# A change to a kernel

A Trainium2 kernel in Tile. Each change is traced through the code before it is run; then its result is given, and at the end why.

## The reference

~~~python
import math
import jax
import jax.numpy as jnp
from jax import lax
import numpy as np
D_MODEL = 2048
BATCH = 1
SEQ = 256
DEPTH = 1
DIFF_WIDTH = D_MODEL // 2
SB_WIDTH = D_MODEL - DIFF_WIDTH
DIFF_QK_DIM = 64
DIFF_V_DIM = 2 * DIFF_QK_DIM
DIFF_HEADS = DIFF_WIDTH // DIFF_V_DIM
SB_HEAD_DIM = 128
SB_HEADS = SB_WIDTH // SB_HEAD_DIM
D_FF = 4 * D_MODEL
ROPE_THETA = 500000.0
ROPE_FRACTION_DEN = 4
BLOCK_Q = 128
NORM_EPS = 1e-6
NEG_INF = -1e30
PROJ_SPLITS = (
    2 * DIFF_HEADS * DIFF_QK_DIM,
    2 * DIFF_HEADS * DIFF_QK_DIM,
    DIFF_HEADS * DIFF_V_DIM,
    SB_HEADS * SB_HEAD_DIM,
    SB_HEADS * SB_HEAD_DIM,
    SB_HEADS * SB_HEAD_DIM,
)
PROJ_WIDTH = sum(PROJ_SPLITS)
kernel_name = "hymba_diff_stickbreaking_hybrid"
def rmsnorm(x, g):
    xf = x.astype(jnp.float32)
    y = xf * lax.rsqrt(jnp.mean(jnp.square(xf), axis=-1, keepdims=True) + NORM_EPS)
    return (y * g.astype(jnp.float32)).astype(x.dtype)
def partial_rotary(x, pos):
    d = x.shape[-1]
    rot = d // ROPE_FRACTION_DEN
    half = rot // 2
    inv_freq = ROPE_THETA ** (-jnp.arange(0, rot, 2, dtype=jnp.float32) / rot)
    ang = pos.astype(jnp.float32)[:, None] * inv_freq[None, :]
    cos = jnp.cos(ang)[None, :, None, :]
    sin = jnp.sin(ang)[None, :, None, :]
    xr = x[..., :rot].astype(jnp.float32)
    x1, x2 = xr[..., :half], xr[..., half:]
    rotated = jnp.concatenate([x1 * cos - x2 * sin, x2 * cos + x1 * sin], axis=-1)
    return jnp.concatenate([rotated.astype(x.dtype), x[..., rot:]], axis=-1)
def to_blocks(a):
    b, s = a.shape[0], a.shape[1]
    return jnp.swapaxes(a.reshape(b, s // BLOCK_Q, BLOCK_Q, *a.shape[2:]), 0, 1)
def from_blocks(a):
    a = jnp.swapaxes(a, 0, 1)
    return a.reshape(a.shape[0], a.shape[1] * a.shape[2], *a.shape[3:])
def differential_attention(q1, q2, k1, k2, v, lam):
    s_len = q1.shape[1]
    key_pos = jnp.arange(s_len)
    scale = DIFF_QK_DIM ** -0.5
    def block(args):
        qb1, qb2, qpos = args
        causal = key_pos[None, :] <= qpos[:, None]
        def probs(qb, k):
            sc = jnp.einsum("bqhd,bkhd->bhqk", qb, k,
                            preferred_element_type=jnp.float32) * scale
            return jax.nn.softmax(jnp.where(causal, sc, NEG_INF), axis=-1)
        w = probs(qb1, k1) - lam * probs(qb2, k2)
        return jnp.einsum("bhqk,bkhd->bqhd", w.astype(v.dtype), v)
    qpos = jnp.arange(s_len).reshape(-1, BLOCK_Q)
    out = lax.map(block, (to_blocks(q1), to_blocks(q2), qpos))
    return from_blocks(out)
def stick_breaking_attention(q, k, v):
    s_len = q.shape[1]
    key_pos = jnp.arange(s_len)
    scale = SB_HEAD_DIM ** -0.5
    def block(args):
        qb, qpos = args
        strict = key_pos[None, :] < qpos[:, None]
        z = jnp.einsum("bqhd,bkhd->bhqk", qb, k,
                       preferred_element_type=jnp.float32) * scale
        log_beta = jax.nn.log_sigmoid(z)
        log_one_minus = jnp.where(strict, jax.nn.log_sigmoid(-z), 0.0)
        log_stick = lax.cumsum(log_one_minus, axis=3, reverse=True) - log_one_minus
        a = jnp.where(strict, jnp.exp(log_beta + log_stick), 0.0)
        return jnp.einsum("bhqk,bkhd->bqhd", a.astype(v.dtype), v)
    qpos = jnp.arange(s_len).reshape(-1, BLOCK_Q)
    out = lax.map(block, (to_blocks(q), qpos))
    return from_blocks(out)
def setup_inputs(seed: int = 0) -> dict:
    key = jax.random.key(seed)
    ks = jax.random.split(key, 16)
    f32 = jnp.float32
    def normal(k, shape, scale):
        return jax.random.normal(k, shape, f32) * scale
    return {
        "x": normal(ks[0], (BATCH, SEQ, D_MODEL), 1.0),
        "ln1": 1.0 + normal(ks[1], (DEPTH, D_MODEL), 0.02),
        "w_in": normal(ks[2], (DEPTH, D_MODEL, PROJ_WIDTH), D_MODEL ** -0.5),
        "lambda_q1": normal(ks[3], (DEPTH, DIFF_QK_DIM), 0.1),
        "lambda_k1": normal(ks[4], (DEPTH, DIFF_QK_DIM), 0.1),
        "lambda_q2": normal(ks[5], (DEPTH, DIFF_QK_DIM), 0.1),
        "lambda_k2": normal(ks[6], (DEPTH, DIFF_QK_DIM), 0.1),
        "diff_head_norm": 1.0 + normal(ks[7], (DEPTH, DIFF_V_DIM), 0.02),
        "sb_head_norm": 1.0 + normal(ks[8], (DEPTH, SB_HEAD_DIM), 0.02),
        "w_out": normal(ks[9], (DEPTH, DIFF_WIDTH + SB_WIDTH, D_MODEL), (DIFF_WIDTH + SB_WIDTH) ** -0.5),
        "ln2": 1.0 + normal(ks[10], (DEPTH, D_MODEL), 0.02),
        "w_mlp_in": normal(ks[11], (DEPTH, D_MODEL, D_FF), D_MODEL ** -0.5),
        "w_mlp_out": normal(ks[12], (DEPTH, D_FF, D_MODEL), 0.2 * D_FF ** -0.5),
        "ln_f": 1.0 + normal(ks[13], (D_MODEL,), 0.02),
    }
def reference(x, ln1, w_in, lambda_q1, lambda_k1, lambda_q2, lambda_k2,
              diff_head_norm, sb_head_norm, w_out, ln2, w_mlp_in, w_mlp_out, ln_f):
    b, s_len, _ = x.shape
    pos = jnp.arange(s_len)
    split_points = list(np.cumsum(PROJ_SPLITS)[:-1])
    for l in range(DEPTH):
        lam_init = 0.8 - 0.6 * math.exp(-0.3 * l)
        h = rmsnorm(x, ln1[l])
        proj = h @ w_in[l]
        dq, dk, dv, sq, sk, sv = jnp.split(proj, split_points, axis=-1)
        dq = dq.reshape(b, s_len, DIFF_HEADS, 2, DIFF_QK_DIM)
        dk = dk.reshape(b, s_len, DIFF_HEADS, 2, DIFF_QK_DIM)
        q1 = partial_rotary(dq[..., 0, :], pos)
        q2 = partial_rotary(dq[..., 1, :], pos)
        k1 = partial_rotary(dk[..., 0, :], pos)
        k2 = partial_rotary(dk[..., 1, :], pos)
        dv = dv.reshape(b, s_len, DIFF_HEADS, DIFF_V_DIM)
        lam = (jnp.exp(jnp.sum(lambda_q1[l].astype(jnp.float32) * lambda_k1[l].astype(jnp.float32)))
               - jnp.exp(jnp.sum(lambda_q2[l].astype(jnp.float32) * lambda_k2[l].astype(jnp.float32)))
               + lam_init)
        diff_out = differential_attention(q1, q2, k1, k2, dv, lam)
        diff_out = rmsnorm(diff_out, diff_head_norm[l]) * (1.0 - lam_init)
        sq = sq.reshape(b, s_len, SB_HEADS, SB_HEAD_DIM)
        sk = sk.reshape(b, s_len, SB_HEADS, SB_HEAD_DIM)
        sv = sv.reshape(b, s_len, SB_HEADS, SB_HEAD_DIM)
        sb_out = rmsnorm(stick_breaking_attention(sq, sk, sv), sb_head_norm[l])
        mixed = jnp.concatenate([diff_out.reshape(b, s_len, DIFF_WIDTH),
                                 sb_out.reshape(b, s_len, SB_WIDTH)], axis=-1)
        x = x + mixed @ w_out[l]
        h = rmsnorm(x, ln2[l])
        x = x + jnp.square(jax.nn.relu(h @ w_mlp_in[l])) @ w_mlp_out[l]
    return rmsnorm(x, ln_f)
_first_inputs = setup_inputs
def setup_inputs(seed=0):
    import zlib
    import numpy as np
    out = dict(_first_inputs(seed))
    spreads = {}
    factors = {'ln1': 2.785,
     'lambda_q1': 4.798,
     'lambda_k1': 3.482,
     'lambda_q2': 8.0,
     'diff_head_norm': 6.236,
     'sb_head_norm': 5.155,
     'ln2': 8.0,
     'ln_f': 2.775}
    for name, (base, spread) in spreads.items():
        noise = np.random.default_rng([zlib.crc32(name.encode()), seed]).standard_normal(out[name].shape)
        drawn = base * np.exp(spread * noise) if base else spread * noise
        out[name] = jnp.asarray(drawn.astype(out[name].dtype))
    for name, factor in factors.items():
        out[name] = (out[name] * factor).astype(out[name].dtype)
    return out
_narrow_inputs = setup_inputs
def setup_inputs(seed=0):
    out = dict(_narrow_inputs(seed))
    wider = {'lambda_q2': 12.0, 'diff_head_norm': 3.85, 'sb_head_norm': 3.8, 'ln_f': 3.12}
    for name, times in wider.items():
        mean = out[name].mean()
        out[name] = (mean + times * (out[name] - mean)).astype(out[name].dtype)
    return out
_drawn_inputs = setup_inputs
def setup_inputs(seed=0):
    import zlib
    import numpy as np
    out = dict(_drawn_inputs(seed))
    spreads = {}
    factors = {'lambda_q2': 6.33}
    for name, (base, spread) in spreads.items():
        noise = np.random.default_rng([zlib.crc32(name.encode()), seed]).standard_normal(out[name].shape)
        drawn = base * np.exp(spread * noise) if base else spread * noise
        out[name] = jnp.asarray(drawn.astype(out[name].dtype))
    for name, factor in factors.items():
        out[name] = (out[name] * factor).astype(out[name].dtype)
    return out
~~~

## The kernel

This version passes the check below. Parts that the changes do not touch are left out, as marked.

~~~python
import math
from collections import deque
from contextlib import ExitStack
import concourse.bass as bass
import concourse.tile as tile
from concourse import mybir
from concourse.masks import make_identity
from concourse._compat import with_exitstack
F32 = mybir.dt.float32
F32R = mybir.dt.float32r
BF16 = mybir.dt.bfloat16
AF = mybir.ActivationFunctionType
ALU = mybir.AluOpType
AX = mybir.AxisListType
PSUM = bass.MemoryType.PSUM
P = 128
S = 256
D = 2048
DFF = 4 * D
NT = S // P
KT = D // P
NB = 512
CK = 4
HK = 2
HG = 4
EPS = 1e-6
NEG = -1e30
BIG = 3.0e38
LAM_INIT = 0.8 - 0.6 * math.exp(-0.3 * 0)
# ... lines 30 to 52 left out
):
    nc = tc.nc
    nc.scalar.preload_act_table_set("natural_log_exp_and_others")
    cpool = ctx.enter_context(tc.tile_pool(name="cpool", bufs=1))
    wpool = ctx.enter_context(tc.tile_pool(name="wpool", bufs=W_BUFS))
    spool = ctx.enter_context(tc.tile_pool(name="spool", bufs=S_BUFS))
    apool = ctx.enter_context(tc.tile_pool(name="apool", bufs=16))
# ... lines 60 to 79 stand in the diff
    nc.gpsimd.memset(negtri, -1.0)
    nc.gpsimd.affine_select(out=negtri, in_=negtri, compare_op=ALU.is_ge, fill=0.0,
                            base=0, pattern=[[-1, P]], channel_multiplier=1)
# ... lines 83 to 99 stand in the diff
        vc = tiny.tile([P, n], F32, tag=f"vc{n}", name=f"vc_{name}")
        nc.vector.tensor_scalar_min(vc, v, BIG)
        lv = tiny.tile([P, n], F32, tag=f"lv{n}", name=f"lv_{name}")
        nc.scalar.activation(lv, vc, AF.Ln)
        r0 = tiny.tile([P, n], F32, tag=f"r0{n}", name=f"r0_{name}")
        nc.scalar.activation(r0, lv, AF.Exp, scale=-0.5)
        a = tiny.tile([P, n], F32, tag=f"a{n}", name=f"a_{name}")
        nc.vector.scalar_tensor_tensor(a, vc, -0.5, r0, op0=ALU.mult, op1=ALU.mult)
        nc.vector.tensor_tensor(a, a, r0, op=ALU.mult)
        nc.vector.scalar_tensor_tensor(a, a, 1.5, r0, op0=ALU.add, op1=ALU.mult)
        nc.vector.scalar_tensor_tensor(r, v, BIG, a, op0=ALU.is_le, op1=ALU.mult)
# ... lines 111 to 125 left out
    chunks = []
    def add_chunk(view, products, after=None, pools=None):
        c = len(chunks)
        chunks.append(view)
        nh = CK // HK
        for h in range(nh):
            jobs.append((c, h, products, after if h == nh - 1 else None, pools))
    wt = {}
    sp = {}
    state = {"dma": 0, "conv": 0, "job": 0}
    def issue_dma():
# ... lines 137 to 149 stand in the diff
        i = state["conv"]
        if i >= len(jobs):
            return
        c, h, _, _, pools = jobs[i]
        state["conv"] += 1
        if c is None:
            return
# ... lines 157 to 165 stand in the diff
            issue_dma()
    side = deque()
    hooks = {}
    def tick(n=2):
        for task in list(side)[:n]:
            try:
                next(task)
            except StopIteration:
                side.remove(task)
# ... lines 175 to 187 left out
    def products_acc(get_acc, act, k0, first, last):
        def f(h, wh, wl):
            acc = get_acc()
            for j in range(HK):
                kt = k0 + h * HK + j
                a = act(kt)
                for t in range(NT):
                    st = slice(t * P, (t + 1) * P)
                    s0 = first and h == 0 and j == 0
# ... lines 197 to 203 stand in the diff
    def act_xs(kt):
        return xs[kt // HK][:, kt % HK]
    def act_mix(kt):
        return mixT[kt // HK][:, kt % HK]
    ps_acc = ctx.enter_context(tc.tile_pool(name="ps_acc", bufs=4, space=PSUM))
    ps_tp = ctx.enter_context(tc.tile_pool(name="ps_tp", bufs=1, space=PSUM))
    attn = ExitStack()
# ... lines 211 to 231 stand in the diff
                for j in range(HK):
                    kt = p2 * HK + j
                    for t in range(NT):
# ... lines 235 to 241 stand in the diff
    def x_norm():
        for nb in range(4):
            for t in range(NT):
                sumsq(ss1[:, t, nb:nb + 1], xt[nb][:, t, :], f"x{nb}{t}")
        ss1t = tiny.tile([P, NT], F32, tag="sst", name="ss1t")
# ... lines 247 to 285 stand in the diff
                    nc.tensor.transpose(tp[:, hh * S + t * P:hh * S + (t + 1) * P],
                                        src[:, t, h * P:(h + 1) * P], ident)
            yield
            nc.vector.tensor_copy(dst[:, hp * 2:hp * 2 + 2, :],
                                  tp.rearrange("p (h s) -> p h s", h=2))
        grp[kind] = dst
    def finish_pair(o, g, kt2, name):
        ov = o.rearrange("p (g c) -> p g c", c=P)
        sq = ap_.tile([P, 4, P], F32, tag="sq", name=f"sq_{name}", bufs=1)
        nc.scalar.activation(sq, ov, AF.Square)
        ss = tiny.tile([P, 4], F32, tag="hss", name=f"hss_{name}")
# ... lines 297 to 303 stand in the diff
        for i in range(4):
            nc.tensor.transpose(tp[:, i * P:(i + 1) * P], on[:, i, :], ident)
        yield
        mixT[kt2] = apool.tile([P, HK, 2, S], F32R, tag="act", name=f"mixT{kt2}")
        split_pair(mixT[kt2], tp, g, False)
    def diff_task(gi):
        while f"dk{gi}" not in grp:
            yield
        qT, kT, v = grp[f"dq{gi}"], grp[f"dk{gi}"], grp[f"dv{gi}", "src"]
        for h in range(HG):
            nm = f"d{gi}{h}"
            sc = ps_sc.tile([P, 2, 512], F32, tag="sc", name=f"sc_{nm}")
            for m in range(2):
                dm = slice(m * 64, (m + 1) * 64)
                nc.tensor.matmul(sc[:, m, P:3 * P], identb, dmask, start=True, stop=False,
                                 skip_group_check=True)
                nc.tensor.matmul(sc[:, m, 0:S], qT[dm, h, P:S], kT[dm, h, 0:S],
                                 start=False, stop=False, skip_group_check=True)
                nc.tensor.matmul(sc[:, m, S:S + P], qT[dm, h, 0:P], kT[dm, h, 0:P],
                                 start=False, stop=True, skip_group_check=True)
            yield
# ... lines 325 to 331 stand in the diff
                for m in range(2):
                    nc.scalar.activation(e[:, m, segs[qt]], sc[:, m, segs[qt]], AF.Exp,
                                         bias=nm4[:, qt, m:m + 1],
                                         accum_out=es[:, qt, m:m + 1])
# ... lines 336 to 346 stand in the diff
            for i in range(3):
                nc.tensor.transpose(tp[:, i * P:(i + 1) * P], w[:, i * P:(i + 1) * P], ident)
            wT = ap_.tile([P, 3 * P], F32, tag="wT", name=f"wT_{nm}")
            nc.scalar.copy(wT, tp[:, :3 * P])
# ... lines 351 to 357 left out
    def pv_products(o, h, lhs0, lhs1, v):
        for qt, lhs in ((0, lhs0), (1, lhs1)):
            c0 = ((h % 2) * 2 + qt) * P
            for kb, l in enumerate(lhs):
                nc.tensor.matmul(o[:, c0:c0 + P], l, v[:, kb, h * P:(h + 1) * P],
                                 start=kb == 0, stop=kb == len(lhs) - 1)
    def sb_task(gi):
        while f"sk{gi}" not in grp:
            yield
        qT, kT = grp[f"sq{gi}"], grp[f"sk{gi}"]
        for hp in range(HG // 2):
            nm = f"s{gi}{hp}"
# ... lines 370 to 398 stand in the diff
            yield
# ... lines 400 to 410 stand in the diff
        def get_acc():
            if not acc:
                for t in range(NT):
                    acc[t] = ps_acc.tile([P, NB], F32, tag="acc", name=f"acc_{kind}{t}")
            return acc
        def after():
# ... lines 417 to 438 stand in the diff
        def f():
            if nb not in oacc:
                oacc[nb] = [ps_acc.tile([P, NB], F32, tag="acc", name=f"oacc{nb}{t}") for t in range(NT)]
            return oacc[nb]
        return f
    ss2 = cpool.tile([P, NT, 4], F32, name="ss2")
    xs2 = [None] * (KT // HK)
    def x2_task(nb):
        for p2 in range(nb * 2, nb * 2 + 2):
            tp = ps_tp.tile([P, HK * S], F32, tag="tp", name=f"x2tp{p2}")
            for j in range(HK):
                kt = p2 * HK + j
                for t in range(NT):
                    nc.tensor.transpose(tp[:, j * S + t * P:j * S + (t + 1) * P],
# ... lines 453 to 459 stand in the diff
                nc.vector.tensor_tensor(xt[nb][:, t, :], xt[nb][:, t, :], oacc[nb][t], op=ALU.add)
            side.append(x2_task(nb))
            for t in range(NT):
                sumsq(ss2[:, t, nb:nb + 1], xt[nb][:, t, :], f"x2{nb}{t}")
        return f
    def out_chunk(nb, c):
        view = w_out[0, c * CK * P:(c + 1) * CK * P, nb * NB:(nb + 1) * NB].rearrange("(k p) n -> p k n", p=P)
        last = c == KT // CK - 1
        add_chunk(view, products_acc(get_oacc(nb), act_mix, c * CK, c == 0, last),
                  oafter(nb) if last else None)
    for nb in (0, 1):
# ... lines 471 to 473 left out
    for nb in (0, 1):
        out_chunk(nb, KT // CK - 1)
    for nb in (2, 3):
        for c in range(KT // CK):
# ... lines 478 to 483 stand in the diff
        pool = mlp["ps"] if i < 3 else ps_acc
        return pool.tile([P, NB], F32, tag="acc", name=name)
    FQ = 4
    FG = DFF // FQ // NB
    aT = {}
    ss3 = cpool.tile([P, NT, 5], F32, name="ss3")
    rs2 = {}
# ... lines 491 to 516 stand in the diff
            if i % 2 == 0:
                pair = apool.tile([P, HK, 2, S], F32R, tag="act", name=f"aT{nm}")
                aT[q, kt // 2] = pair
            pair = aT[q, kt // 2]
            t1 = mlp["sb"].tile([P, S], F32, tag="t1", name=f"t1_{nm}")
            nc.scalar.copy(t1, acc[i][:, S:2 * S])
            s = mlp["sb"].tile([P, S], F32, tag="s", name=f"s_{nm}")
            nc.vector.tensor_tensor(s, acc[i][:, 0:S], t1, op=ALU.add)
            nc.vector.scalar_tensor_tensor(s, s, 0.0, s, op0=ALU.max, op1=ALU.mult)
            nc.scalar.copy(pair[:, i % 2, 0, :], s)
            nc.vector.tensor_tensor(pair[:, i % 2, 1, :], s, pair[:, i % 2, 0, :].bitcast(F32),
# ... lines 528 to 534 stand in the diff
            if not acc:
                for t in range(NT):
                    acc[t] = bank(f"ma{q}{nb}{t}")
            return acc
        def act(kt):
            return aT[q, kt // 2][:, kt % 2]
        def after():
            for t in range(NT):
                residual(nb, t, acc[t], slice(0, NB))
                if q == FQ - 1:
                    square_sum(nb, t, slice(0, NB), nb)
                    nc.vector.tensor_tensor(xt[nb][:, t, :], xt[nb][:, t, :],
                                            lnf_t[:, nb * NB:(nb + 1) * NB], op=ALU.mult)
        r0 = q * (DFF // FQ)
# ... lines 549 to 566 left out
        def first_token_tile(c):
            def f(h, wh, wl):
                kept[c * (CK // HK) + h] = (wh, wl)
                for j in range(HK):
                    passes(get_acc()[0], 0, slice(0, NB), c * CK + h * HK + j, (wh, wl))
# ... lines 572 to 579 stand in the diff
                cs = slice(hc * half, (hc + 1) * half)
# ... lines 581 to 589 stand in the diff
            add_chunk(views[c], first_token_tile(c), first_done if c == KT // CK - 1 else None,
                      (act_tag, act_tag) if c < 2 else None)
        for hc in range(2):
            jobs.append((None, 0, second_token_tile(hc), None, None))
    def residual(nb, t, acc, cs):
        y = xt[nb][:, t, cs]
        nc.vector.scalar_tensor_tensor(y, acc, rs2["r"][:, t:t + 1], y, op0=ALU.mult, op1=ALU.add)
    def square_sum(nb, t, cs, i):
# ... lines 598 to 620 stand in the diff
        for nb in range(4):
            out_group(q, nb)
    for _ in range(W_BUFS):
        issue_dma()
    run_jobs(n_out0)
    while any(m is None for m in mixT):
        tick()
    attn.close()
# ... lines 629 to 635 stand in the diff
    rr2 = cpool.tile([P, NT], F32, name="rr2")
    nc.vector.tensor_scalar(rr2, ss2t, 1.0 / D, EPS, op0=ALU.mult, op1=ALU.add)
    nc.vector.reciprocal(rr2, rr2)
    rs2["r"] = rr2
# ... lines 640 to 650 left out
def kernel(**inputs):
# ... lines 652 to 658 left out
    tensors = [(name, inputs[name]) for name in _INS] + [("rope", _rope_table())]
    for name, a in tensors:
        a = _np.ascontiguousarray(a)
        arrays[f"in_{name}_dram"] = a
        args.append(nc.dram_tensor(f"in_{name}_dram", a.shape, _mybir.dt.from_np(a.dtype), kind="ExternalInput").ap())
# ... lines 664 to 670 stand in the diff
    return got[0]
~~~

## The check

Each version is built for the chip and then run in the instruction-level simulator with its race detector on. The run must end, and the outputs must be finite and agree with the reference within bounds. A version can fail by a data race, a semaphore race, a deadlock, NaN or inf, wrong values, a read of memory that it has not written, or a refusal by the build. The simulator fills memory that was never written with NaN and refuses most reads of bytes that still belong to an earlier tile. Tile gives a tile its slot at its first write; tiles of one tag take their slots in the order in which the code first writes them, while other ready work may be reordered; a deadlock over slots is found when the kernel is built.

## Change 1, to the kernel above

~~~diff
--- before.py
+++ after.py
@@ -60,20 +60,25 @@
     tiny = ctx.enter_context(tc.tile_pool(name="tiny", bufs=4))
     x_v = x[0].rearrange("(t p) c -> p t c", p=P)
     xt = [cpool.tile([P, NT, NB], F32, tag=f"x{nb}", name=f"x{nb}") for nb in range(4)]
-    rows = cpool.tile([2 * KT + 2, P], F32, name="rows")
-    nc.scalar.dma_start(rows[0:KT, :], ln1[0].rearrange("(k p) -> k p", p=P))
-    nc.scalar.dma_start(rows[KT:2 * KT, :], ln2[0].rearrange("(k p) -> k p", p=P))
-    nc.scalar.dma_start(rows[2 * KT:2 * KT + 1, :], diff_head_norm)
-    nc.scalar.dma_start(rows[2 * KT + 1:2 * KT + 2, :], sb_head_norm)
+    rows1 = cpool.tile([KT, P], F32, name="rows1")
+    rows2 = cpool.tile([KT + 2, P], F32, name="rows2")
     lamv = cpool.tile([P, 4, 64], F32, name="lamv")
-    for i, l in enumerate((lambda_q1, lambda_k1, lambda_q2, lambda_k2)):
-        nc.gpsimd.dma_start(lamv[:, i, :], l[0].partition_broadcast(P))
     rope_t = cpool.tile([P, NT, 2, 16], F32, name="rope_t")
-    nc.gpsimd.dma_start(rope_t, rope)
+    def small_loads():
+        nc.sync.dma_start(rows2[0:KT, :], ln2[0].rearrange("(k p) -> k p", p=P))
+        nc.sync.dma_start(rows2[KT:KT + 1, :], diff_head_norm)
+        nc.sync.dma_start(rows2[KT + 1:KT + 2, :], sb_head_norm)
+        nc.sync.dma_start(rope_t, rope)
+        for i, l in enumerate((lambda_q1, lambda_k1, lambda_q2, lambda_k2)):
+            nc.sync.dma_start(lamv[:, i, :], l[0].partition_broadcast(P))
     ident = cpool.tile([P, P], F32, name="ident")
     make_identity(nc, ident)
     one_c = cpool.tile([P, 1], F32, name="one_c")
     nc.vector.memset(one_c, 1.0)
+    eps_c = cpool.tile([P, 1], F32, name="eps_c")
+    nc.vector.memset(eps_c, EPS)
+    three_c = cpool.tile([P, 1], F32, name="three_c")
+    nc.vector.memset(three_c, 3.0)
     identb = cpool.tile([P, P], BF16, name="identb")
     nc.gpsimd.tensor_copy(identb, ident)
     negtri = cpool.tile([P, P], F32, name="negtri")
@@ -83,17 +88,18 @@
     negone = cpool.tile([P, P], F32, name="negone")
     nc.gpsimd.memset(negone, -1.0)
     dmask = cpool.tile([P, 2 * P], BF16, name="dmask")
-    smask = cpool.tile([P, 3 * P], BF16, name="smask")
+    smask = cpool.tile([P, 2 * P], BF16, name="smask")
     nc.gpsimd.memset(dmask, 0.0)
     nc.gpsimd.memset(smask, 0.0)
     for seg in (0, 1):
         sl = dmask[:, seg * P:(seg + 1) * P]
         nc.gpsimd.affine_select(out=sl, in_=sl, compare_op=ALU.is_ge, fill=NEG,
                                 base=0, pattern=[[-1, P]], channel_multiplier=1)
-    for seg in (0, 2):
         sl = smask[:, seg * P:(seg + 1) * P]
         nc.gpsimd.affine_select(out=sl, in_=sl, compare_op=ALU.is_ge, fill=NEG,
                                 base=-1, pattern=[[1, P]], channel_multiplier=-1)
+    negtri_r = cpool.tile([P, P], F32R, name="negtri_r")
+    nc.vector.tensor_copy(negtri_r, negtri)
     def rsqrt_mean(ss, n, width, name, r):
         v = tiny.tile([P, n], F32, tag=f"v{n}", name=f"v_{name}")
         nc.vector.tensor_scalar(v, ss, 1.0 / width, EPS, op0=ALU.mult, op1=ALU.add)
@@ -137,13 +143,19 @@
         c = state["dma"]
         if c < len(chunks):
             t = wpool.tile([P, CK, NB], F32, tag="w", name=f"w{c}")
-            if c < len(xt):
-                nc.sync.dma_start(xt[c], x_v[:, :, c * NB:(c + 1) * NB])
-            if c < 2:
-                for h in range(0, CK, HK):
-                    nc.sync.dma_start(t[:, h:h + HK, :], chunks[c][:, h:h + HK, :])
+            if c == 0:
+                for h in range(2):
+                    cs = slice(h * S, (h + 1) * S)
+                    nc.sync.dma_start(xt[0][:, :, cs], x_v[:, :, cs])
+                    if h == 0:
+                        nc.sync.dma_start(rows1, ln1[0].rearrange("(k p) -> k p", p=P))
+                    nc.sync.dma_start(t[:, h * HK:(h + 1) * HK, :], chunks[0][:, h * HK:(h + 1) * HK, :])
             else:
+                if c < len(xt):
+                    nc.sync.dma_start(xt[c], x_v[:, :, c * NB:(c + 1) * NB])
                 nc.sync.dma_start(t, chunks[c])
+            if c == 1:
+                small_loads()
             wt[c] = t
             state["dma"] += 1
     def issue_conv():
@@ -157,9 +169,11 @@
         w = wt[c][:, h * HK:(h + 1) * HK, :]
         ph, pl = pools or ((spool, "wh"), (spool, "wl"))
         wh = ph[0].tile([P, HK, NB], F32R, tag=ph[1], name=f"wh{i}")
-        nc.scalar.copy(wh, w)
+        for j in (range(HK) if i == 0 else (slice(0, HK),)):
+            state["wh"] = nc.scalar.copy(wh[:, j], w[:, j])
         wl = pl[0].tile([P, HK, NB], F32R, tag=pl[1], name=f"wl{i}")
-        nc.vector.tensor_tensor(wl, w, wh.bitcast(F32), op=ALU.subtract)
+        for j in (range(HK) if i == 0 else (slice(0, HK),)):
+            state["wl"] = nc.vector.tensor_tensor(wl[:, j], w[:, j], wh[:, j].bitcast(F32), op=ALU.subtract)
         sp[i] = (wh, wl)
         if h == CK // HK - 1:
             del wt[c]
@@ -197,7 +211,22 @@
                     s1 = last and h == CK // HK - 1 and j == HK - 1
                     nc.tensor.matmul(acc[t], a[:, 0, st], wh[:, j, :], start=s0, stop=False)
                     nc.tensor.matmul(acc[t], a[:, 0, st], wl[:, j, :], start=False, stop=False)
-                    nc.tensor.matmul(acc[t], a[:, 1, st], wh[:, j, :], start=False, stop=s1)
+                    state["mm"] = nc.tensor.matmul(acc[t], a[:, 1, st], wh[:, j, :], start=False, stop=s1)
+        return f
+    def products_T(get_acc, act, k0, done):
+        def f(h, wh, wl):
+            acc = get_acc()
+            for i in range(NB // P):
+                fs = slice(i * P, (i + 1) * P)
+                for j in range(HK):
+                    kt = k0 + h * HK + j
+                    a = act(kt)
+                    nc.tensor.matmul(acc[i], wh[:, j, fs], a.rearrange("p a s -> p (a s)"),
+                                     start=kt == 0, stop=False, skip_group_check=True)
+                    state["mm"] = nc.tensor.matmul(acc[i][:, S:2 * S], wl[:, j, fs], a[:, 0, :],
+                                                   start=False, stop=kt == KT - 1, skip_group_check=True)
+                if kt == KT - 1:
+                    done(i)
         return f
     xs = [None] * (KT // HK)
     mixT = [None] * (KT // HK)
@@ -211,21 +240,26 @@
     ap_ = attn.enter_context(tc.tile_pool(name="attn", bufs=2))
     ps_sc = attn.enter_context(tc.tile_pool(name="ps_sc", bufs=1, space=PSUM))
     ps_o = attn.enter_context(tc.tile_pool(name="ps_o", bufs=1, space=PSUM))
-    gps = ps_sc.tile([P, 2 * KT + 2], F32, tag="sc", name="gps")
-    nc.tensor.transpose(gps, rows, ident[:2 * KT + 2, :2 * KT + 2])
-    gT = cpool.tile([P, 2 * KT + 2], F32, name="gT")
-    nc.vector.tensor_copy(gT, gps)
+    def norm_columns(rows, n, name):
+        gps = ps_sc.tile([P, n], F32, tag="sc", name=f"ps_{name}")
+        nc.tensor.transpose(gps, rows, ident[:n, :n])
+        g = cpool.tile([P, n], F32, name=name)
+        nc.vector.tensor_copy(g, gps)
+        return g
+    gT = {}
     ghd = cpool.tile([P, 1], F32, name="ghd")
-    ghs = gT[:, 2 * KT + 1:2 * KT + 2]
+    neglam = cpool.tile([P, 1], F32, name="neglam")
     ss1 = cpool.tile([P, NT, 4], F32, name="ss1")
     rstd1 = cpool.tile([P, NT], F32, name="rstd1")
     rstd_dq = cpool.tile([P, NT], F32, name="rstd_dq")
-    rstd_sq = cpool.tile([P, NT], F32, name="rstd_sq")
+    rstd_row = {k: cpool.tile([P, S], F32, name=f"rstd_row_{k}") for k in ("sq", "sk")}
     def sumsq(dst, src, name):
         junk = cpool.tile([P, NB], F32, tag="junk", name=f"junk_{name}")
         nc.scalar.activation(junk, src, AF.Square, accum_out=dst)
     def x_columns(nb):
         def f():
+            if nb == 0:
+                gT[1] = norm_columns(rows1, KT, "g1T")
             for p2 in (2 * nb, 2 * nb + 1):
                 pool, tag = ((ps_tp, "tp"), (ps_o, "o"))[p2 % 2]
                 tp = pool.tile([P, HK * S], F32, tag=tag, name=f"xtp{p2}")
@@ -235,7 +269,7 @@
                         nc.tensor.transpose(tp[:, j * S + t * P:j * S + (t + 1) * P],
                                             xt[nb][:, t, (kt % 4) * P:(kt % 4 + 1) * P], ident)
                 xs[p2] = apool.tile([P, HK, 2, S], F32R, tag="act", name=f"xs{p2}")
-                split_pair(xs[p2], tp, gT[:, p2 * HK:(p2 + 1) * HK], True)
+                split_pair(xs[p2], tp, gT[1][:, p2 * HK:(p2 + 1) * HK], True)
         return f
     for nb in range(4):
         hooks[max(0, 2 * nb - 1)] = x_columns(nb)
@@ -247,39 +281,53 @@
         nc.vector.tensor_reduce(ss1t, ss1, axis=AX.X, op=ALU.add)
         rsqrt_mean(ss1t, NT, D, "rstd1", rstd1)
         nc.vector.tensor_scalar_mul(rstd_dq, rstd1, 64.0 ** -0.5)
-        nc.vector.tensor_scalar_mul(rstd_sq, rstd1, 128.0 ** -0.5)
-        nc.vector.tensor_scalar_mul(ghd, gT[:, 2 * KT:2 * KT + 1], 1.0 - LAM_INIT)
-    hooks[6] = x_norm
-    lamp = cpool.tile([P, 2, 64], F32, name="lamp")
-    nc.vector.tensor_tensor(lamp, lamv[:, 0::2, :], lamv[:, 1::2, :], op=ALU.mult)
-    lams = cpool.tile([P, 2], F32, name="lams")
-    nc.vector.tensor_reduce(lams, lamp, axis=AX.X, op=ALU.add)
-    lame = cpool.tile([P, 2], F32, name="lame")
-    nc.scalar.activation(lame, lams, AF.Exp)
-    neglam = cpool.tile([P, 1], F32, name="neglam")
-    nc.vector.scalar_tensor_tensor(neglam, lame[:, 1:2], -LAM_INIT, lame[:, 0:1],
-                                   op0=ALU.add, op1=ALU.subtract)
+        dg = ap_.tile([P, NT, P], F32, tag="on", name="rstd_diag", bufs=1)
+        for t in range(NT):
+            nc.vector.tensor_scalar_mul(dg[:, t, :], ident, rstd1[:, t:t + 1])
+        rp = ps_sc.tile([P, S], F32, tag="sc", name="rstd_row_ps")
+        nc.tensor.matmul(rp, negone, dg.rearrange("p t s -> p (t s)"), start=True, stop=True)
+        nc.vector.tensor_scalar_mul(rstd_row["sk"], rp, -1.0)
+        nc.vector.tensor_scalar_mul(rstd_row["sq"], rp, -(128.0 ** -0.5))
+    def parameters():
+        g = norm_columns(rows2, KT + 2, "g2T")
+        gT[2] = g
+        nc.vector.tensor_scalar_mul(ghd, g[:, KT:KT + 1], 1.0 - LAM_INIT)
+        lamp = cpool.tile([P, 2, 64], F32, name="lamp")
+        nc.vector.tensor_tensor(lamp, lamv[:, 0::2, :], lamv[:, 1::2, :], op=ALU.mult)
+        lams = cpool.tile([P, 2], F32, name="lams")
+        nc.vector.tensor_reduce(lams, lamp, axis=AX.X, op=ALU.add)
+        lame = cpool.tile([P, 2], F32, name="lame")
+        nc.scalar.activation(lame, lams, AF.Exp)
+        nc.vector.scalar_tensor_tensor(neglam, lame[:, 1:2], -LAM_INIT, lame[:, 0:1],
+                                       op0=ALU.add, op1=ALU.subtract)
+    def x_norm_parameters():
+        with ExitStack() as st:
+            st.enter_context(tc.issue_after(state["wh"].ins))
+            st.enter_context(tc.issue_after(state["wl"].ins))
+            st.enter_context(tc.issue_after(state["mm"].ins))
+            x_norm()
+            parameters()
+    hooks[6] = x_norm_parameters
     grp = {}
-    def prep_task(kind, blk, scale):
+    def prep_task(kind):
         src = grp[kind, "src"]
-        if kind[0] == "d":
-            v = src.rearrange("p t (g c) -> p t g c", c=64)
-            cs = rope_t[:, :, 0:1, :]
-            sn = rope_t[:, :, 1:2, :]
-            ro = ap_.tile([P, NT, 8, 16], F32, tag="ro", name=f"ro_{blk}", bufs=1)
-            rs = ap_.tile([P, NT, 8, 16], F32, tag="rs", name=f"rs_{blk}", bufs=1)
-            for t in range(NT):
-                nc.vector.tensor_tensor(ro[:, t, :, 0:8], v[:, t, :, 8:16],
-                                        sn[:, t, :, 0:8].broadcast_to([P, 8, 8]), op=ALU.mult)
-                nc.vector.tensor_tensor(ro[:, t, :, 8:16], v[:, t, :, 0:8],
-                                        sn[:, t, :, 8:16].broadcast_to([P, 8, 8]), op=ALU.mult)
-                nc.vector.tensor_tensor(rs[:, t], v[:, t, :, 0:16],
-                                        cs[:, t].broadcast_to([P, 8, 16]), op=ALU.mult)
-                nc.vector.tensor_tensor(v[:, t, :, 0:16], ro[:, t], rs[:, t], op=ALU.add)
-            yield
-        dst = ap_.tile([P, HG, S], F32, tag="qkT", name=f"T_{blk}", bufs=4)
+        v = src.rearrange("p t (g c) -> p t g c", c=64)
+        cs = rope_t[:, :, 0:1, :]
+        sn = rope_t[:, :, 1:2, :]
+        ro = ap_.tile([P, NT, 8, 16], F32, tag="ro", name=f"ro_{kind}", bufs=1)
+        rs = ap_.tile([P, NT, 8, 16], F32, tag="rs", name=f"rs_{kind}", bufs=1)
+        for t in range(NT):
+            nc.vector.tensor_tensor(ro[:, t, :, 0:8], v[:, t, :, 8:16],
+                                    sn[:, t, :, 0:8].broadcast_to([P, 8, 8]), op=ALU.mult)
+            nc.vector.tensor_tensor(ro[:, t, :, 8:16], v[:, t, :, 0:8],
+                                    sn[:, t, :, 8:16].broadcast_to([P, 8, 8]), op=ALU.mult)
+            nc.vector.tensor_tensor(rs[:, t], v[:, t, :, 0:16],
+                                    cs[:, t].broadcast_to([P, 8, 16]), op=ALU.mult)
+            nc.vector.tensor_tensor(v[:, t, :, 0:16], ro[:, t], rs[:, t], op=ALU.add)
+        yield
+        dst = ap_.tile([P, HG, S], F32, tag="qkT", name=f"T_{kind}", bufs=4)
         for hp in range(HG // 2):
-            tp = ps_tp.tile([P, 2 * S], F32, tag="tp", name=f"tp_{blk}_{hp}")
+            tp = ps_tp.tile([P, 2 * S], F32, tag="tp", name=f"tp_{kind}_{hp}")
             for hh in range(2):
                 h = hp * 2 + hh
                 for t in range(NT):
@@ -297,7 +345,7 @@
         nc.vector.tensor_reduce(ss, sq, axis=AX.X, op=ALU.add)
         r = tiny.tile([P, 4], F32, tag="hr", name=f"hr_{name}")
         rsqrt_mean(ss, 4, P, name, r)
-        on = ap_.tile([P, 4, P], F32, tag="on", name=f"on_{name}")
+        on = ap_.tile([P, 4, P], F32, tag="on", name=f"on_{name}", bufs=1)
         nc.vector.tensor_tensor(on, ov, r.unsqueeze(2).broadcast_to([P, 4, P]), op=ALU.mult)
         yield
         tp = ps_tp.tile([P, 2 * S], F32, tag="tp", name=f"mtp_{name}")
@@ -325,7 +373,7 @@
             nm4 = tiny.tile([P, 2, 2], F32, tag="nmax", name=f"nmax_{nm}")
             nc.vector.tensor_reduce(nm4[:, 1, :], sc[:, :, 0:S], axis=AX.X, op=ALU.max, negate=True)
             nc.vector.tensor_reduce(nm4[:, 0, :], sc[:, :, S:S + P], axis=AX.X, op=ALU.max, negate=True)
-            e = ap_.tile([P, 2, 3 * P], F32, tag="e", name=f"e_{nm}")
+            e = ap_.tile([P, 2, 3 * P], F32, tag="e", name=f"e_{nm}", bufs=3)
             es = tiny.tile([P, 2, 2], F32, tag="es", name=f"es_{nm}")
             segs = {1: slice(0, S), 0: slice(S, S + P)}
             for qt in (1, 0):
@@ -336,11 +384,11 @@
             er = tiny.tile([P, 2, 2], F32, tag="er", name=f"er_{nm}")
             nc.vector.reciprocal(er, es)
             nc.vector.tensor_scalar_mul(er[:, :, 1], er[:, :, 1], neglam)
-            w = ap_.tile([P, 3 * P], F32, tag="w", name=f"pw_{nm}")
+            w = e[:, 0, :]
             for qt in (1, 0):
                 s = segs[qt]
-                nc.vector.tensor_scalar_mul(w[:, s], e[:, 1, s], er[:, qt, 1:2])
-                nc.vector.scalar_tensor_tensor(w[:, s], e[:, 0, s], er[:, qt, 0:1], w[:, s],
+                nc.vector.tensor_scalar_mul(e[:, 1, s], e[:, 1, s], er[:, qt, 1:2])
+                nc.vector.scalar_tensor_tensor(w[:, s], w[:, s], er[:, qt, 0:1], e[:, 1, s],
                                                op0=ALU.mult, op1=ALU.add)
             yield
             tp = ps_tp.tile([P, 2 * S], F32, tag="tp", name=f"wtp_{nm}")
@@ -370,29 +418,34 @@
             sc = ps_sc.tile([P, 2, 512], F32, tag="sc", name=f"sc_{nm}")
             for hh in range(2):
                 h = hp * 2 + hh
-                nc.tensor.matmul(sc[:, hh, :3 * P], identb, smask, start=True, stop=False,
+                nc.tensor.matmul(sc[:, hh, P:3 * P], identb, smask, start=True, stop=False,
                                  skip_group_check=True)
-                nc.tensor.matmul(sc[:, hh, 0:S], kT[:, h, 0:P], qT[:, h, 0:S],
-                                 start=False, stop=False, skip_group_check=True)
-                nc.tensor.matmul(sc[:, hh, S:S + P], kT[:, h, P:S], qT[:, h, P:S],
-                                 start=False, stop=False, skip_group_check=True)
+                for i, (kb, qt) in enumerate(((0, 1), (0, 0), (1, 1))):
+                    nc.tensor.matmul(sc[:, hh, i * P:(i + 1) * P], kT[:, h, kb * P:(kb + 1) * P],
+                                     qT[:, h, qt * P:(qt + 1) * P],
+                                     start=False, stop=False, skip_group_check=True)
             yield
             z = sc[:, :, :3 * P]
-            t = ap_.tile([P, 2, 3 * P], F32, tag="e", name=f"t_{nm}")
+            t = ap_.tile([P, 2, 3 * P], F32, tag="e", name=f"t_{nm}", bufs=3)
             nc.scalar.activation(t, z, AF.Abs)
             nc.scalar.activation(t, t, AF.Exp, scale=-1.0)
             nc.scalar.activation(t, t, AF.Ln, bias=one_c)
             nc.vector.scalar_tensor_tensor(t, z, 0.0, t, op0=ALU.max, op1=ALU.add)
+            th = ap_.tile([P, 2, 3 * P], F32R, tag="th", name=f"th_{nm}", bufs=1)
+            tl = ap_.tile([P, 2, 3 * P], F32R, tag="tl", name=f"tl_{nm}", bufs=1)
+            nc.scalar.copy(th, t)
+            nc.vector.tensor_tensor(tl, t, th.bitcast(F32), op=ALU.subtract)
+            yield
             yield
             for hh in range(2):
-                nc.tensor.matmul(sc[:, hh, 0:S], negtri, t[:, hh, 0:S],
+                nc.tensor.matmul(sc[:, hh, 0:P], negone, t[:, hh, 2 * P:3 * P],
                                  start=False, stop=False, skip_group_check=True)
-                nc.tensor.matmul(sc[:, hh, S:S + P], negtri, t[:, hh, S:S + P],
+                nc.tensor.matmul(sc[:, hh, 0:3 * P], negtri_r, th[:, hh, :],
                                  start=False, stop=False, skip_group_check=True)
-                nc.tensor.matmul(sc[:, hh, P:S], negone, t[:, hh, S:S + P],
+                nc.tensor.matmul(sc[:, hh, 0:3 * P], negtri_r, tl[:, hh, :],
                                  start=False, stop=True, skip_group_check=True)
             yield
-            a = ap_.tile([P, 2, 3 * P], F32, tag="a", name=f"a_{nm}")
+            a = ap_.tile([P, 2, 3 * P], F32, tag="e", name=f"a_{nm}", bufs=3)
             nc.scalar.activation(a, z, AF.Exp)
             while (f"sv{gi}", "src") not in grp:
                 yield
@@ -400,11 +453,33 @@
             v = grp[f"sv{gi}", "src"]
             o = ps_o.tile([P, 512], F32, tag="o", name=f"o_{nm}")
             for hh in range(2):
-                pv_products(o, hp * 2 + hh, [a[:, hh, 0:P]], [a[:, hh, P:S], a[:, hh, S:S + P]], v)
-            yield
-            yield from finish_pair(o, ghs, KT // HK // 2 + (gi * HG + hp * 2) // 2, nm)
+                pv_products(o, hp * 2 + hh, [a[:, hh, P:2 * P]], [a[:, hh, 0:P], a[:, hh, 2 * P:3 * P]], v)
+            yield
+            yield from finish_pair(o, gT[2][:, KT + 1:KT + 2], KT // HK // 2 + (gi * HG + hp * 2) // 2, nm)
     cols = {"dq": 0, "dk": 1024, "dv": 2048, "sq": 3072, "sk": 4096, "sv": 5120}
     order = [f"{k}{g}" for g2 in ("d", "s") for g in range(2) for k in (g2 + "q", g2 + "k", g2 + "v")]
+    def proj_T_block(kind):
+        c0 = cols[kind[:2]] + int(kind[2]) * NB
+        acc = {}
+        dst = {}
+        def get_acc():
+            if not acc:
+                for i in range(HG):
+                    acc[i] = ps_acc.tile([P, NB], F32, tag="acc", name=f"acc_{kind}{i}")
+                dst[0] = ap_.tile([P, HG, S], F32, tag="qkT", name=f"T_{kind}", bufs=4)
+            return acc
+        def done(i):
+            t1 = ap_.tile([P, S], F32, tag="t1", name=f"t1_{kind}{i}", bufs=1)
+            nc.scalar.copy(t1, acc[i][:, S:2 * S])
+            nc.vector.tensor_tensor(t1, acc[i][:, 0:S], t1, op=ALU.add)
+            nc.vector.tensor_tensor(dst[0][:, i, :], t1, rstd_row[kind[:2]], op=ALU.mult)
+        def after():
+            grp[kind] = dst[0]
+            if kind[1] == "k":
+                side.append(sb_task(int(kind[2])))
+        for c in range(KT // CK):
+            view = w_in[0, c * CK * P:(c + 1) * CK * P, c0:c0 + NB].rearrange("(k p) n -> p k n", p=P)
+            add_chunk(view, products_T(get_acc, act_xs, c * CK, done), after if c == KT // CK - 1 else None)
     def proj_block(kind):
         c0 = cols[kind[:2]] + int(kind[2]) * NB
         acc = {}
@@ -417,22 +492,20 @@
             isv = kind[1] == "v"
             dst = ap_.tile([P, NT, NB], F32, tag="v" if isv else "qk", name=f"src_{kind}",
                            bufs=2)
-            sc_ = rstd1 if kind[1] != "q" else (rstd_dq if kind[0] == "d" else rstd_sq)
+            sc_ = rstd_dq if kind[1] == "q" else rstd1
             for t in range(NT):
                 nc.scalar.activation(dst[:, t, :], acc[t], AF.Copy, scale=sc_[:, t:t + 1])
             grp[kind, "src"] = dst
             if not isv:
-                side.append(prep_task(kind, kind, None))
+                side.append(prep_task(kind))
             if kind[:2] == "dv":
                 side.append(diff_task(int(kind[2])))
-            if kind[:2] == "sk":
-                side.append(sb_task(int(kind[2])))
         for c in range(KT // CK):
             view = w_in[0, c * CK * P:(c + 1) * CK * P, c0:c0 + NB].rearrange("(k p) n -> p k n", p=P)
             add_chunk(view, products_acc(get_acc, act_xs, c * CK, c == 0, c == KT // CK - 1),
                       after if c == KT // CK - 1 else None)
     for kind in order:
-        proj_block(kind)
+        (proj_T_block if kind[:2] in ("sq", "sk") else proj_block)(kind)
     n_proj = len(jobs)
     oacc = {}
     def get_oacc(nb):
@@ -453,7 +526,7 @@
                                         xt[nb][:, t, (kt % 4) * P:(kt % 4 + 1) * P], ident)
             yield
             xs2[p2] = apool.tile([P, HK, 2, S], F32R, tag="act", name=f"xs2_{p2}")
-            split_pair(xs2[p2], tp, gT[:, KT + p2 * HK:KT + (p2 + 1) * HK], True)
+            split_pair(xs2[p2], tp, gT[2][:, p2 * HK:(p2 + 1) * HK], True)
     def oafter(nb):
         def f():
             for t in range(NT):
@@ -478,6 +551,10 @@
             out_chunk(nb, c)
     n_out = len(jobs)
     mlp = {"n": 0}
+    def act_xs2(kt):
+        while xs2[kt // HK] is None:
+            tick()
+        return xs2[kt // HK][:, kt % HK]
     def bank(name):
         i = mlp["n"] % 7
         mlp["n"] += 1
@@ -491,26 +568,11 @@
     def in_group(q, g):
         f0 = (q * FG + g) * NB
         acc = {}
-        def products(c):
-            def f(h, wh, wl):
-                if not acc:
-                    for i in range(4):
-                        acc[i] = bank(f"ia{q}{g}{i}")
-                for i in range(4):
-                    fs = slice(i * P, (i + 1) * P)
-                    for j in range(HK):
-                        kt = c * CK + h * HK + j
-                        while xs2[kt // HK] is None:
-                            tick()
-                        a = xs2[kt // HK][:, kt % HK]
-                        last = kt == KT - 1
-                        nc.tensor.matmul(acc[i], wh[:, j, fs], a.rearrange("p a s -> p (a s)"),
-                                         start=kt == 0, stop=False, skip_group_check=True)
-                        nc.tensor.matmul(acc[i][:, S:2 * S], wl[:, j, fs], a[:, 0, :],
-                                         start=False, stop=last, skip_group_check=True)
-                    if kt == KT - 1:
-                        evacuate(i)
-            return f
+        def get_acc():
+            if not acc:
+                for i in range(NB // P):
+                    acc[i] = bank(f"ia{q}{g}{i}")
+            return acc
         def evacuate(i):
             nm = f"{q}{g}{i}"
             kt = g * 4 + i
@@ -528,7 +590,7 @@
                                     op=ALU.subtract)
         for c in range(KT // CK):
             view = w_mlp_in[0, c * CK * P:(c + 1) * CK * P, f0:f0 + NB].rearrange("(k p) n -> p k n", p=P)
-            add_chunk(view, products(c))
+            add_chunk(view, products_T(get_acc, act_xs2, c * CK, evacuate))
     def out_group(q, nb):
         acc = {}
         def get_acc():
@@ -572,8 +634,9 @@
             return f
         def first_done():
             residual(nb, 0, acc[0], slice(0, NB))
+            base = square_base(0, nb)
             square_sum(nb, 0, slice(0, NB), nb)
-            finish_tokens(0)
+            finish_tokens(0, base)
         def second_token_tile(hc):
             def f(h, wh, wl):
                 o = acc[1] if hc == 0 else bank("ma_last")
@@ -581,9 +644,11 @@
                 for kt in range(KT):
                     passes(o[:, :half], 1, cs, kt, kept[kt // HK])
                 residual(nb, 1, o[:, :half], cs)
+                if hc == 1:
+                    base = square_base(1, nb + 1)
                 square_sum(nb, 1, cs, nb + hc)
                 if hc == 1:
-                    finish_tokens(1)
+                    finish_tokens(1, base)
             return f
         act_tag = (apool, "act")
         for c in range(KT // CK):
@@ -598,23 +663,41 @@
         y = xt[nb][:, t, cs]
         junk = cpool.tile([P, NB], F32, tag="junk", name=f"junk3{nb}{t}{i}")
         nc.scalar.activation(junk[:, cs], y, AF.Square, accum_out=ss3[:, t, i:i + 1])
-    def finish_tokens(t):
-        n = 4 + t
-        sst = tiny.tile([P, 1], F32, tag="sst1", name=f"sst3{t}")
-        nc.vector.tensor_reduce(sst, ss3[:, t, 0:n], axis=AX.X, op=ALU.add)
+    def square_base(t, n):
+        b = tiny.tile([P, 1], F32, tag="sqb", name=f"sqb{t}")
+        nc.vector.tensor_reduce(b, ss3[:, t, 0:n], axis=AX.X, op=ALU.add)
+        return b
+    def finish_tokens(t, base):
+        last = ss3[:, t, 3 + t:4 + t]
+        vm = tiny.tile([P, 1], F32, tag="fvm", name=f"fvm{t}")
+        nc.vector.tensor_scalar(vm, last, base, BIG, op0=ALU.add, op1=ALU.min)
+        lv = tiny.tile([P, 1], F32, tag="flv", name=f"flv{t}")
+        nc.scalar.activation(lv, vm, AF.Ln, bias=eps_c, scale=1.0 / D)
+        r0 = tiny.tile([P, 1], F32, tag="fr0", name=f"fr0{t}")
+        nc.scalar.activation(r0, lv, AF.Exp, scale=-0.5)
+        v = tiny.tile([P, 1], F32, tag="fv", name=f"fv{t}")
+        nc.vector.tensor_scalar(v, vm, 1.0 / D, EPS, op0=ALU.mult, op1=ALU.add)
+        ok = tiny.tile([P, 1], F32, tag="fok", name=f"fok{t}")
+        nc.vector.tensor_scalar(ok, vm, BIG, -0.5, op0=ALU.is_lt, op1=ALU.mult)
+        a = tiny.tile([P, 1], F32, tag="fa", name=f"fa{t}")
+        nc.vector.tensor_tensor(a, v, r0, op=ALU.mult)
+        nc.vector.scalar_tensor_tensor(a, a, r0, three_c, op0=ALU.mult, op1=ALU.subtract)
         rf = cpool.tile([P, 1], F32, tag=f"rf{t}", name=f"rf{t}")
-        rsqrt_mean(sst, 1, D, f"rf{t}", rf)
+        nc.vector.scalar_tensor_tensor(rf, a, r0, ok, op0=ALU.mult, op1=ALU.mult)
         o_v = out[0, t * P:(t + 1) * P, :]
-        for nb in (3, 1, 0, 2):
-            y = xt[nb][:, t, :]
-            cs = slice(nb * NB, (nb + 1) * NB)
+        h = NB // 2
+        pieces = [(nc.vector, 0, 0, h), (nc.scalar, 1, 0, NB), (nc.vector, 0, h, NB), (nc.vector, 2, 0, NB),
+                  (nc.vector, 3, 0, NB)]
+        for eng, nb, c0, c1 in pieces:
+            y = xt[nb][:, t, c0:c1]
+            cs = slice(nb * NB + c0, nb * NB + c1)
             if nb == 3:
                 nc.vector.scalar_tensor_tensor(y, y, rf, lnf_t[:, cs], op0=ALU.mult, op1=ALU.mult)
-            elif nb == 1:
+            elif eng is nc.scalar:
                 nc.scalar.activation(y, y, AF.Copy, scale=rf)
             else:
                 nc.vector.tensor_scalar_mul(y, y, rf)
-            (nc.scalar if nb == 1 else nc.sync).dma_start(o_v[:, cs], y)
+            (nc.scalar if eng is nc.scalar else nc.sync).dma_start(o_v[:, cs], y)
     for q in range(FQ):
         for g in range(FG):
             in_group(q, g)
@@ -629,7 +712,7 @@
     mlp["sb"] = ctx.enter_context(tc.tile_pool(name="mlp_sb", bufs=3))
     mlp["ps"] = ctx.enter_context(tc.tile_pool(name="mlp_ps", bufs=3, space=PSUM))
     lnf_t = mlp["sb"].tile([P, D], F32, tag="lnf", name="lnf_t", bufs=1)
-    nc.gpsimd.dma_start(lnf_t, ln_f.partition_broadcast(P))
+    nc.sync.dma_start(lnf_t, ln_f.partition_broadcast(P))
     run_jobs(n_out)
     ss2t = cpool.tile([P, NT], F32, name="ss2t")
     nc.vector.tensor_reduce(ss2t, ss2, axis=AX.X, op=ALU.add)
@@ -664,7 +747,7 @@
     for i, (shape, dtype) in enumerate(_OUTS):
         dt = _mybir.dt.from_np(_np.dtype(dtype))
         args.append(nc.dram_tensor(f"out_{i}_dram", shape, dt, kind="ExternalOutput").ap())
-    with _tile.TileContext(nc) as tc:
+    with _tile.TileContext(nc, schedule_with_timeline_sim=True) as tc:
         tile_hybrid_layer(tc, *args)
     r = _run(nc, [arrays], core_ids=[0])
     got = tuple(r.results[0][f"out_{i}_dram"] for i in range(len(_OUTS)))
~~~

### Trace

1. Hunks in order.
   - Setup: `rows` becomes `rows1`/`rows2`; small DMAs move to `small_loads`; `eps_c`, `three_c` and `negtri_r` are new; `smask` shrinks to [P,256].
   - `issue_dma`: chunk 0 and `xt[0]` load in halves; `small_loads` runs at c == 1.
   - `issue_conv`: job 0 is split by j; handles are kept in `state`.
   - `products_T` is added.
   - `norm_columns`, `rstd_row`, `parameters` and `issue_after` at hook 6; tag `on` goes to bufs 1.
   - `prep_task` now serves d kinds only.
   - Diff: `w` lives in `e[:, 0, :]`; tag `e` has bufs 3.
   - Stick-breaking: segments reordered, `th`/`tl` added, `a` moves to tag `e`.
   - `proj_T_block` for sq/sk.
   - MLP-in uses `products_T`; the final norm is rewritten; `lnf_t` goes on the sync queue; the scheduler gets a flag.

2. Loads. For c = 0, h = 0 writes `xt[0]` columns 0:256, `rows1`, and `t[:, 0:2]`; h = 1 writes 256:512 and `t[:, 2:4]`. All of both tiles is covered. `rows2` gets rows 0:16, 16 and 17, its full 18. `small_loads` is reached in `for _ in range(W_BUFS): issue_dma()` if W_BUFS is at least 2, or else at a later `issue_dma`. `rope_t`, `lamv` and `rows2` are first read at hook 6 or later. Plain F32 copies from sync involve neither cast nor accumulate, so the hardware queue may carry them.

3. Conversion. For i = 0, j = 0 and 1 write `wh[:, 0]` and `wh[:, 1]`; other i use `slice(0, HK)`. Every element of `wh` and `wl` is written before the products read them.

4. Norm columns. Transposing [16,128] with `ident[:16,:16]` gives [128,16]; `rows2` gives [128,18]. g1T is read by `x_columns` as `p2*2:(p2+1)*2`, up to 16. In g2T, columns 0:16 are ln2, 16 is the diff norm and 17 the stick-breaking norm; the readers use `p2 * HK`, `KT` and `KT + 1`, which agree. Do g1T and g2T share a slot? Even if they did, the last g1T read (hook 5) precedes the g2T write (hook 6) in the code.

5. `rstd_row`. `dg` is diag(rstd) per token tile. `negone.T @ dg` puts -rstd[s] on every partition; times -1 gives rstd, and times -(128^-0.5) gives the scaled query row. The two rows have separate names.

6. Could `issue_after` close a cycle at hook 6? `state["mm"]`, `["wh"]` and `["wl"]` exist by then from jobs 0 to 5. The latest conversions may be ahead, but their slots depend on matmuls of projection jobs, which need `xs` and accumulators, not rstd. The evacuation after job 7 is the first to read `rstd_dq`. The lookahead lines are left out; no printed edge leads back.

7. `products_T`. For kt = 0, `start=True` clears the bank and writes 512 columns [wh·hi | wh·lo]; the next adds wl·hi to S:2S. At kt = 15, `done(i)` follows both j. `done` adds the halves and multiplies by the row: one PSUM input in the first DVE op, none in the second. Output [feature, token] for head i is the layout that the former transposes gave. Four accumulators fit `ps_acc` bufs 4, with `done` releasing each. The MLP use gives the same matmuls as the removed `products`.

8. Stick-breaking start. `identb × smask` with `start=True` covers P:3P and clears the bank's bits. Segment 0 (kb 0, qt 1) then writes with `start=False` on clear bits and overwrites, as the Trainium skill's PSUM page states; segments 1 and 2 accumulate on the mask. smask keeps q - k - 1 >= 0 in both halves: strict causality for (0,0) and (1,1).

9. Suffix sums. `negtri[p, j]` is -1 for p >= j, so each segment gets minus the inclusive suffix of softplus. Segment 0 also needs all of key block 1 for queries of tile 1: `negone` times `t[:, hh, 2P:3P]`, which is added. `th + tl` keeps the precision; both operands are F32R, and -1 is exact. `pv_products` takes `a[P:2P]` for qt 0, and `a[0:P]`, `a[2P:3P]` for qt 1. These match the new order.

10. Slots of tag `e`. Now `t`, `a` and the diff `e` share three slots, and `ps_sc` has one. A cycle is conceivable: task A holds `sc` until `Exp` writes A's `a`; if task B's `e` or `t` is written between A's `t` and A's `a` in code order, B's tile precedes `a` in the tag, yet it needs `sc`, which A still holds. Do such tasks interleave? `tick` advances the first two tasks. dv1 ends at job 47 and sk0 at job 63. At one tick per job that is 16 steps for `diff_task(1)`; with about three yields per head and two in each `finish_pair`, its fourth `e` comes near step 13. sb task 0 writes `t` about two steps after job 63. Lines 351 to 357 and the tick calls are left out, so the margin is not certain, but the order appears to hold. sb task 0 needs about 20 steps, including the wait for sv0 at job 71; sb task 1 starts after job 87. The last sb task meets no other task that uses `e`.

11. `qkT` with 4 slots: T_sq0 is written near job 55 and needs T_dq0, whose diff task 0 started at job 24: 32 jobs for about 16 to 20 steps. T_sq1, near job 79, needs T_dq1, freed around the mid sixties. `th`/`tl` with bufs 1 have one user at a time on that order.

12. Diff in place: `e[:, 1, s]` is scaled, then `w = w*er0 + e1`; elementwise on the same addresses with ordered dependencies. The transposes read `w` before its slot passes on.

13. Final norm. For t = 0, with nb = 3 last, base sums 0:3 and `last` is 3:4; for t = 1 base sums 0:4 and `last` is 4:5. rf = (v·r0² - 3)·r0·(-0.5) is the Newton step. At the BIG cap `ok` is 0, as before. Pieces cover block 0 in two halves plus 1, 2 and 3, so every output column is stored.

14. Space: `th`/`tl` +6 KiB, `e` +3, `t1` +1, rows +2; `a` -6, `w` -3, `on` -2, plus small tiles. Net growth is near 2 KiB; the total cannot be formed from the printed lines.

15. Weighing: arithmetic, masks and indices close. The riskiest new access is `a` in tag `e` while `sc` has one slot; it is held safe by the spacing of tasks at `side.append(sb_task(...))`, which is not fully printed. A pass is forecast, with a slot deadlock as the chief alternative and lack of space after it.

Verdict before the run: it passes the check (chance of passing: 75 in 100).

### Result

The version passed the check.

## Why change 1 passed

A near version produced NaN or inf:

~~~text
NonfiniteError: ps_g1T_130 has 2048 nan elements, 100%
~~~

From that version to this one:

~~~diff
--- before.py
+++ after.py
@@ -247,6 +247,5 @@
         nc.vector.tensor_copy(g, gps)
         return g
-    g1T = norm_columns(rows1, KT, "g1T")
-    g2T = {}
+    gT = {}
     ghd = cpool.tile([P, 1], F32, name="ghd")
     neglam = cpool.tile([P, 1], F32, name="neglam")
@@ -260,4 +259,6 @@
     def x_columns(nb):
         def f():
+            if nb == 0:
+                gT[1] = norm_columns(rows1, KT, "g1T")
             for p2 in (2 * nb, 2 * nb + 1):
                 pool, tag = ((ps_tp, "tp"), (ps_o, "o"))[p2 % 2]
@@ -269,5 +270,5 @@
                                             xt[nb][:, t, (kt % 4) * P:(kt % 4 + 1) * P], ident)
                 xs[p2] = apool.tile([P, HK, 2, S], F32R, tag="act", name=f"xs{p2}")
-                split_pair(xs[p2], tp, g1T[:, p2 * HK:(p2 + 1) * HK], True)
+                split_pair(xs[p2], tp, gT[1][:, p2 * HK:(p2 + 1) * HK], True)
         return f
     for nb in range(4):
@@ -290,5 +291,5 @@
     def parameters():
         g = norm_columns(rows2, KT + 2, "g2T")
-        g2T[0] = g
+        gT[2] = g
         nc.vector.tensor_scalar_mul(ghd, g[:, KT:KT + 1], 1.0 - LAM_INIT)
         lamp = cpool.tile([P, 2, 64], F32, name="lamp")
@@ -455,5 +456,5 @@
                 pv_products(o, hp * 2 + hh, [a[:, hh, P:2 * P]], [a[:, hh, 0:P], a[:, hh, 2 * P:3 * P]], v)
             yield
-            yield from finish_pair(o, g2T[0][:, KT + 1:KT + 2], KT // HK // 2 + (gi * HG + hp * 2) // 2, nm)
+            yield from finish_pair(o, gT[2][:, KT + 1:KT + 2], KT // HK // 2 + (gi * HG + hp * 2) // 2, nm)
     cols = {"dq": 0, "dk": 1024, "dv": 2048, "sq": 3072, "sk": 4096, "sv": 5120}
     order = [f"{k}{g}" for g2 in ("d", "s") for g in range(2) for k in (g2 + "q", g2 + "k", g2 + "v")]
@@ -526,5 +527,5 @@
             yield
             xs2[p2] = apool.tile([P, HK, 2, S], F32R, tag="act", name=f"xs2_{p2}")
-            split_pair(xs2[p2], tp, g2T[0][:, p2 * HK:(p2 + 1) * HK], True)
+            split_pair(xs2[p2], tp, gT[2][:, p2 * HK:(p2 + 1) * HK], True)
     def oafter(nb):
         def f():
~~~

The easiest place to break was the order of the `rows1` load and its reader. The earlier kernel loaded `rows` inline, above the transpose into `gps`. After the change the load sits inside `issue_dma`, which first runs at `for _ in range(W_BUFS):`, near the end of the function.

The passing version calls `norm_columns(rows1, KT, "g1T")` inside `x_columns` under `if nb == 0`. That body is stored as `hooks[0]`. Hooks belong to the job run, and `run_jobs(n_out0)` follows the `issue_dma()` loop. The call inside `run_jobs` is in left-out lines, but the pass fits it.

The near version called `g1T = norm_columns(rows1, KT, "g1T")` while the function was still being set up. Its transpose was therefore recorded before any write of `rows1`. Tile orders a read only behind writes already recorded, so nothing made it wait. The simulator's NaN fill passed through the transpose into all 128 × 16 = 2048 elements of `ps_g1T`, which is the 100% reported.

The same rule covers `rows2`, `lamv` and `rope_t`: `small_loads` runs at `c == 1`, and their readers are hook 6 or later tasks. The rule comes from the code's recording order and the message.

On a chip. No chip run of this version is shown, and a pass in the simulator leaves that open.

The trace in hindsight. The forecast was right, but the deciding point was only half closed. Step 2 places `rows2`, `rope_t` and `lamv` before their readers; for `rows1` it gives the write and never the order against its transpose. Step 4 checks shapes and the slot only.

Step 13, "At the BIG cap `ok` is 0, as before", is false. The old test was `v` is_le `BIG` on the mean; the new one is `vm` is_lt `BIG` on the sum. A sum from 3.0e38 to the fp32 limit now gives 0, where it gave a finite factor (not run).

Steps 10 and 11 rested on left-out tick calls, and step 6 partly on left-out lookahead lines. The pass settles their deadlock doubts and the space doubt of step 14 for this build.

To carry over. When a load is moved into a function that is called later, find where that function is first called and check that every reader of the tile is recorded after it, including readers that run during setup.
